# A change to a kernel

A Trainium2 kernel in raw Bass. Each change is traced through the code before it is run; then its result is given, and at the end why.

## The inputs

From the reference program:

~~~python
D_MODEL = 1024
BATCH = 1
SEQ = 256
DEPTH = 2
N_MIXERS = 2
N_HGRN_LAYERS = (DEPTH + 1) // 2
N_DSA_LAYERS = DEPTH // 2
HGRN_EXPAND = 128
HGRN_HEADS = D_MODEL // HGRN_EXPAND
HGRN_DK = HGRN_EXPAND
HGRN_DV = D_MODEL // HGRN_HEADS
HGRN_CHUNK = 32
ATT_HEADS = 16
ATT_HEAD_DIM = D_MODEL // ATT_HEADS
ATT_KV_HEADS = 2
ATT_GROUP = ATT_HEADS // ATT_KV_HEADS
IDX_HEADS = 8
IDX_HEAD_DIM = 64
TOPK_MAX = 256
Q_BLOCK = 128
DSA_SPLITS = (ATT_HEADS * ATT_HEAD_DIM, ATT_KV_HEADS * ATT_HEAD_DIM, ATT_KV_HEADS * ATT_HEAD_DIM,
              IDX_HEADS * IDX_HEAD_DIM, IDX_HEAD_DIM, IDX_HEADS)
DSA_IN_WIDTH = sum(DSA_SPLITS)
REL_BUCKETS = 32
REL_MAX_DIST = 128
D_FF = 2816
CONV_WIDTH = 3
EPS = 1e-6
NEG_BIG = -1e30
TINY = 1e-30
N_EVEN = (DEPTH + 1) // 2
N_ODD = DEPTH // 2
N_NORMS = 6
D_FF_2 = ((8 * D_MODEL // 3 + 127) // 128) * 128
FFN_RES = 0.5
SB_HEADS = 8
SB_HEAD_DIM = 64
SB_WIDTH = SB_HEADS * SB_HEAD_DIM
SB_BLOCK = 128
CONV_CH = D_MODEL // 2
def setup_inputs(seed=0):
    out = dict(first_inputs(seed))
    for name, value in second_inputs(seed + 1).items():
        if name != "x":
            out[name + "_2"] = value
    return out
def setup_inputs(seed=0):
    import zlib
    import numpy as np
    out = dict(_drawn_inputs(seed))
    spreads = {}
    factors = {'gla_b_gate_2': 8.0}
    for name, (base, spread) in spreads.items():
        noise = np.random.default_rng([zlib.crc32(name.encode()), seed]).standard_normal(out[name].shape)
        drawn = base * np.exp(spread * noise) if base else spread * noise
        out[name] = __import__('jax').numpy.asarray(drawn.astype(out[name].dtype))
    for name, factor in factors.items():
        out[name] = (out[name] * factor).astype(out[name].dtype)
    return out
~~~

## The kernel

This version passes the check below. Parts that the changes do not touch are left out, as marked.

~~~python
from contextlib import ExitStack
import math
import numpy as np
import concourse.bass as bass
from concourse import mybir
F32 = mybir.dt.float32
F32R = mybir.dt.float32r
BF16 = mybir.dt.bfloat16
U8 = mybir.dt.uint8
ALU = mybir.AluOpType
ACT = mybir.ActivationFunctionType
AX_X = mybir.AxisListType.X
P = 128
D = 1024
SEQ = 256
NTB = SEQ // P
NK = D // P
FF = 2816
SLAB = 256
NF = FF // SLAB
RING = 4
EPS = 1e-6
# ... lines 23 to 39 left out
IDENT, CAUSAL, STRICT, TRI, ONES, ONEHOT, ZEROS = 0, 128, 256, 384, 512, 640, 1024
CONST_COLS = ZEROS + 512
# ... lines 42 to 65 left out
    def __call__(self, sem, more=1):
        self.n[sem] = self.n.get(sem, 0) + more
        return self.n[sem]
class Uses:
    def __init__(self):
        self.uses = [0] * RING
        self.dmas = [0] * RING
    def take(self, slot, dmas=1):
# ... lines 74 to 77 left out
    def skip(self, slot, n):
        self.uses[slot] += n
        self.dmas[slot] += 16 * n
def build(nc, A, out):
    with ExitStack() as ctx:
        def sb(name, shape, dt=F32):
            return ctx.enter_context(nc.sbuf_tensor(name, shape, dt))
        def sem(name):
            return ctx.enter_context(nc.semaphore(name))
        raw = [sb(f"raw{s}", [P, 2048]) for s in range(RING)]
        w_hi = [sb(f"w_hi{s}", [P, 2048], F32R) for s in range(RING)]
        w_lo = [sb(f"w_lo{s}", [P, 2048], F32R) for s in range(RING)]
# ... lines 90 to 92 left out
        xn = sb("xn", [P, NTB, D])
        g_hi = sb("g_hi", [P, 2, SEQ], F32R)
        g_lo = sb("g_lo", [P, 2, SEQ], F32R)
        const = sb("const", [P, CONST_COLS])
        level_mask = sb("level_mask", [P, len(LEVELS), P], U8)
        cols = sb("cols", [P, 640])
        small = sb("small", [P, 160])
        arena = sb("arena", [P, 16384])
        ps = ctx.enter_context(nc.psum_tensor("ps", [P, 8, 512], F32))
# ... lines 102 to 104 left out
        ssq = small[:, 0:2]
        ms = small[:, 2:4]
        std = small[:, 4:6]
        rstd = small[:, 6:8]
# ... lines 109 to 131 left out
        gain_row = words(15360, 1024)
        bias_x = words(8192, 16 * 256).rearrange("p (h c) -> p h c", h=ATT_HEADS)
        row_of, row_src, n_rows = {}, [], 0
        for name, src in [
            ("attn_norm", A["attn_norm"].rearrange("l (c p) -> (l c) p", p=P)),
            ("ffn_norm", A["ffn_norm"].rearrange("l (c p) -> (l c) p", p=P)),
            ("hgrn_gate_norm", A["hgrn_gate_norm"]),
            ("hgrn_lower_bounds", A["hgrn_lower_bounds"].rearrange("l (c p) -> (l c) p", p=P)),
            ("norm_g_2", A["norm_g_2"].rearrange("l g (c p) -> (l g c) p", p=P)),
# ... lines 141 to 165 left out
        raw_full = [sem(f"raw_full{s}") for s in range(RING)]
        hi_done = [sem(f"hi_done{s}") for s in range(RING)]
        slab_ready = [sem(f"slab_ready{s}") for s in range(RING)]
        slab_used = [sem(f"slab_used{s}") for s in range(RING)]
# ... lines 170 to 176 left out
        h_ready = sem("h_ready")
        rms_sq, rms_ms, rms_std = sem("rms_sq"), sem("rms_ms"), sem("rms_std")
# ... lines 179 to 184 stand in the diff
        silu_done = [sem(f"silu_done{b}") for b in range(2)]
        gt_done = [sem(f"gt_done{b}") for b in range(2)]
        gt_hi = [sem(f"gt_hi{b}") for b in range(2)]
        g_ready = sem("g_ready")
        dve_step = sem("dve_step")
# ... lines 190 to 209 left out
        def row_slab(w, r0):
            return w[bass.ds(r0, SLAB), :].rearrange("(c p) n -> p c n", p=P)
        def raw_cols(s, a=0, n=SLAB):
            return raw[s][:, :].rearrange("p (c n) -> p c n", c=NK)[:, :, a:a + n]
        def raw_rows(s):
            return raw[s][:, :].rearrange("p (c n) -> p c n", c=2)
# ... lines 216 to 218 left out
        FFNS = [ffn_w[0], ffn_w[1], ffn1_w[0], ffn2_w[0], ffn1_w[1], ffn2_w[1]]
# ... lines 220 to 258 left out
        def _(sp):
            ring = Uses()
            def load(slot, pieces):
                u, _ = ring.take(slot, len(pieces))
                sp.wait_ge(slab_ready[slot], u + 1)
                for dst, src in pieces:
                    sp.dma_start(dst, src).then_inc(raw_full[slot], 16)
            def load_four_columns(w, c0, n, stride=RING * SLAB):
                with sp.Fori(0, n) as i:
                    for s in range(RING):
                        sp.wait_ge(slab_ready[s], i + (ring.uses[s] + 1))
                        sp.dma_start(raw_cols(s), col_slab(w, i * stride + (c0 + s * SLAB))).then_inc(raw_full[s], 16)
# ... lines 271 to 275 left out
            def load_ffn(f):
                up, down = FFNS[f]
                load(0, [(raw_cols(0), col_slab(up, 0))])
                load(1, [(raw_cols(1), col_slab(up, FF))])
                with sp.Fori(0, NF - 1) as i:
                    sp.wait_ge(slab_ready[0], i + (ring.uses[0] + 1))
                    sp.dma_start(raw_cols(0), col_slab(up, i * SLAB + SLAB)).then_inc(raw_full[0], 16)
                    sp.wait_ge(slab_ready[1], i + (ring.uses[1] + 1))
                    sp.dma_start(raw_cols(1), col_slab(up, i * SLAB + (FF + SLAB))).then_inc(raw_full[1], 16)
                    sp.wait_ge(slab_ready[2], i + (ring.uses[2] + 1))
# ... lines 286 to 292 stand in the diff
            for s in range(RING):
                load(s, [(raw_cols(s), col_slab(dsa_in, s * SLAB))])
            k0, k1 = (dsa_in[:, DSA_K + 64 * j:DSA_K + 64 * j + 64].rearrange("(c p) n -> p c n", p=P) for j in range(2))
            ki = dsa_in[:, DSA_KI:DSA_KI + 64].rearrange("(c p) n -> p c n", p=P)
            load(0, [(raw_cols(0, 64 * j, 64), k) for j, k in enumerate([k0, k0, k1, k1])])
            load(1, [(raw_cols(1), col_slab(dsa_in, DSA_QI))])
            load(2, [(raw_cols(2), col_slab(dsa_in, DSA_QI + SLAB))])
            load(3, [(raw_cols(3, 0, 64), ki), (raw_cols(3, 64, 64), ki), (raw_cols(3, P, P), col_slab(dsa_in, DSA_V, P))])
# ... lines 301 to 314 left out
            sp.wait_ge(h_ready, 2 * 11)
# ... lines 316 to 318 left out
        def _(pool):
            ring = Uses()
            def low(slot, u):
                pool.wait_ge(hi_done[slot], u + 1)
                pool.tensor_tensor(w_lo[slot][:, :], raw[slot][:, :], w_hi[slot][:, :].bitcast(F32), ALU.subtract)\
                    .then_inc(slab_ready[slot], 1)
            def low_one(slot):
                u, _ = ring.take(slot)
                low(slot, u)
            def low_four(n):
                with pool.Fori(0, n) as i:
                    for s in range(RING):
                        low(s, i + ring.uses[s])
                for s in range(RING):
                    ring.skip(s, n)
            def low_ffn():
# ... lines 335 to 345 stand in the diff
            low_one(0)
            low_four(1)
# ... lines 348 to 350 left out
            low_one(0)
            low_one(1)
# ... lines 353 to 356 left out
            low_one(0)
            low_four(1)
            low_ffn()
        @block.scalar
# ... lines 361 to 366 stand in the diff
                consts += 16
            def link(ins):
                ins.then_inc(act_step, 1)
                act.wait_ge(act_step, want(act_step))
            def high(slot, u, full):
                act.wait_ge(raw_full[slot], full)
                act.wait_ge(slab_used[slot], u + 1)
                act.activation(w_hi[slot][:, :], raw[slot][:, :], ACT.Copy).then_inc(hi_done[slot], 1)
            def high_one(slot, dmas=1):
                high(slot, *ring.take(slot, dmas))
            def high_four(n):
                with act.Fori(0, n) as i:
                    for s in range(RING):
# ... lines 380 to 390 stand in the diff
                        act.wait_ge(turned, want(turned))
# ... lines 392 to 404 stand in the diff
                q0 = f * NF
                def up_done(b, i):
                    if b == 0:
                        act.wait_ge(up_half, i + (q0 + 1))
                    else:
                        act.wait_ge(slab_used[1], i + (b1 - 1 + 2))
                def start_gate(b, i):
                    up_done(b, i)
                    bank = ps[:, 4 + b, :]
# ... lines 414 to 420 left out
                    else:
                        act.activation(ff_s[:, b, :], bank[:, 0:SEQ], ACT.Silu).then_inc(silu_done[b], 1)
                def conv_silu(b, i):
                    act.wait_ge(conv_done[b], i + (f_conv * NF + 1))
                    act.activation(ff_s[:, b, :], ff_c[:, b, 0, :], ACT.Silu).then_inc(silu_done[b], 1)
                def split(b, i):
                    act.wait_ge(gt_done[b], i + (q0 + 2))
                    if b == 0:
# ... lines 429 to 435 stand in the diff
                    if conv:
                        conv_silu(0, i)
                    if not last:
# ... lines 439 to 458 stand in the diff
            for p0, t, k, src in row_src:
                fetch(rows[p0:p0 + k, t, :], src)
            fetch(rel_bias_sb[0:BUCKETS, :], A["rel_bias"])
            high_one(0)
# ... lines 463 to 474 left out
            def linear_attention(H):
                e, cross = la["e"], la["cross"]
                act.wait_ge(la_q, want(la_q))
                act.activation(la["qt"], la["q"], ACT.Copy)
                act.activation(la["kt"], la["k"], ACT.Copy).then_inc(la_init, 1)
                for m in LEVELS + [P]:
                    act.wait_ge(la_diff, want(la_diff))
                    act.activation(e, e, ACT.Exp).then_inc(la_exp, 1)
                act.wait_ge(la_scores, want(la_scores, 8 * (H // 2) + H // 4))
                act.activation(cross[:, 0:H * P], ps[:, 0:H // 4, :].rearrange("p b n -> p (b n)"), ACT.Copy)\
                    .then_inc(la_cross, 1)
                act.wait_ge(la_out, want(la_out))
# ... lines 487 to 489 left out
                act.wait_ge(la_ms, want(la_ms))
                act.activation(head_std[:, 0:2 * H], head_ms[:, 0:2 * H], ACT.Sqrt).then_inc(la_std, 1)
# ... lines 492 to 523 left out
            for tb in range(NTB):
                S = (tb + 1) * P
# ... lines 526 to 532 left out
            def exps(n):
                S = (n // ATT_HEADS + 1) * P
# ... lines 535 to 537 left out
            def copy_turned(n):
                S = (n // ATT_HEADS + 1) * P
# ... lines 540 to 552 left out
            high_one(0)
            high_one(1)
            norm("ffn_norm", 1, 3)
            ffn(True, 1, 1)
            def fetch_gain(src):
                act.dma_start(gain_row, src.unsqueeze(0).broadcast_to([P, D])).then_inc(gain_in, 16)
            def pre(l, g, updates):
                norm("norm_g_2", l * 6 + g, updates)
# ... lines 561 to 568 stand in the diff
                act.wait_ge(h_ready, 2 * updates)
                fetch_gain(A["norm_g_2"][l, 1])
# ... lines 571 to 577 stand in the diff
                high_one(3)
                act.wait_ge(h_ready, 2 * updates)
                fetch_gain(A["norm_g_2"][l, 3])
                if l == 0:
                    hyb = hyb_views()
                    high_four(1)
                    high_one(0)
                    high_one(1)
# ... lines 586 to 611 left out
                    act.activation(ln_std, ln_mv.rearrange("p (b s) -> p b s", s=2)[:, :, 1], ACT.Sqrt).then_inc(cv_std, 1)
# ... lines 613 to 619 left out
                else:
# ... lines 621 to 634 left out
                    link(act.activation(la["e"], la["x"], ACT.Abs))
                    link(act.activation(la["e"], la["e"], ACT.Exp, scale=-1.0))
                    act.activation(la["e"], la["e"], ACT.Ln, bias=1.0).then_inc(gate_ln, 1)
                    linear_attention(GLA_HEADS)
# ... lines 639 to 645 stand in the diff
                fetch_gain(A["norm_g_2"][l, 5])
                ffn(False, 0, 3 + 2 * l)
# ... lines 648 to 654 stand in the diff
            used, want = [0] * RING, Tally()
            def link(ins):
                ins.then_inc(dve_step, 1)
                dve.wait_ge(dve_step, want(dve_step))
            def flat(bank, n=1):
                return ps[:, bank:bank + n, :].rearrange("p b n -> p (b n)")
            def copy_products(n, at, parts=None):
                for j in range(n):
                    s = j % RING
                    used[s] += 1
                    dve.wait_ge(slab_used[s], used[s] + 1)
                    dst, src = arena[:, at + j * 512:at + j * 512 + 512], ps[:, 4 + s, :]
                    if parts is not None:
                        dst, src = dst[0:parts[0], 0:parts[1]], src[0:parts[0], 0:parts[1]]
                    dve.tensor_copy(dst, src).then_inc(proj_free, 1)
            def copy_four(n, at):
                with dve.Fori(0, n) as i:
                    for s in range(RING):
                        dve.wait_ge(slab_used[s], i + (used[s] + 2))
# ... lines 674 to 684 stand in the diff
                        dve.wait_ge(x_hi_done, want(x_hi_done, 2))
# ... lines 686 to 717 stand in the diff
                            def tap(g, k):
                                shift = 2 - k
                                c = i * 2 + (row_of["ffn_conv_w"] + f_conv * 132 + k * 44 + g * 22 + b)
                                dst = ff_c[:, b, g, shift:SEQ]
                                return dve.scalar_tensor_tensor(dst, bank[:, g * SEQ:g * SEQ + SEQ - shift],
                                                                cols[:, bass.ds(c, 1)], dst, ALU.mult, ALU.add)
                            dve.wait_ge(conv_in[b], i + (f_conv * NF + 1))
                            tap(0, 1).then_inc(tap_done[b], 1)
                            tap(1, 1).then_inc(tap_done[b], 1)
                            dve.wait_ge(tap_done[b], i * 2 + (f_conv * NF * 2 + 2))
                            tap(0, 0)
                            tap(1, 0).then_inc(conv_done[b], 1)
                    for b in range(2):
# ... lines 731 to 734 left out
                        dve.tensor_tensor(ff_g[:, b, :], ff_s[:, b, :], up, ALU.mult).then_inc(gt_done[b], 1)
                    for b in range(2):
# ... lines 737 to 744 stand in the diff
                banks = H // 2
                def halves(t, m):
                    v = t.rearrange("p (n two m) -> p n two m", two=2, m=m)
                    return v[:, :, 0, :], v[:, :, 1, :]
                def differences(m):
# ... lines 750 to 753 left out
                    dve.tensor_tensor(e_lo, r, b_lo, ALU.subtract).then_inc(la_diff, 1)
# ... lines 755 to 762 left out
                for n in range(banks):
                    dve.wait_ge(la_scores, want(la_scores))
                    ins = dve.tensor_tensor(by_head(scores, n), by_head(flat(n), 0),
                                            ident.unsqueeze(1).broadcast_to([P, 4, P]), ALU.mult)
                ins.then_inc(la_masked, 1)
                dve.wait_ge(la_init, want(la_init))
                for n, m in enumerate(levels):
                    dve.wait_ge(la_exp, want(la_exp))
                    lo, up = 0, 1
                    dve.tensor_tensor(halves(qt, m)[up], halves(q, m)[up], halves(e, m)[up], ALU.mult)
                    dve.tensor_tensor(halves(kt, m)[lo], halves(k, m)[lo], halves(e, m)[lo], ALU.mult).then_inc(la_factors, 1)
                    if n + 1 < len(levels):
                        dve.wait_ge(la_factors, want(la_factors))
# ... lines 776 to 794 left out
                for tb in range(NTB):
                    for hd in range(H):
                        c = hd * dv
                        ins = dve.scalar_tensor_tensor(
# ... lines 799 to 803 left out
            def low_of_banks(n):
                for b in range(n):
                    dve.wait_ge(x_hi_done, want(x_hi_done))
                    dve.tensor_tensor(x_lo[:, 2 * b:2 * b + 2, :].rearrange("p c t -> p (c t)"), ps[:, 4 + b, :],
                                      x_hi[:, 2 * b:2 * b + 2, :].bitcast(F32).rearrange("p c t -> p (c t)"), ALU.subtract)\
                        .then_inc(x_ready, 1)
            for s in range(RING):
                dve.sem_inc(slab_ready[s], 1)
                dve.sem_inc(slab_used[s], 1)
            for b in range(2):
                dve.sem_inc(gt_done[b], 1)
            dve.sem_inc(proj_free, RING)
# ... lines 816 to 818 left out
            dve.tensor_tensor(lb_a, lb_col, lb_col, ALU.subtract).then_inc(lb_step, 1)
# ... lines 820 to 828 left out
            for hd in range(HG_HEADS):
                f, k = (la[n][:, hd * SEQ:hd * SEQ + SEQ] for n in "fk")
                dve.tensor_scalar(f, f, one_minus_lb[:, hd:hd + 1], lb[:, hd:hd + 1], ALU.mult, ALU.add)
                ins = dve.tensor_scalar(k, k, one_minus_lb[:, hd:hd + 1], None, ALU.mult)
            link(ins)
# ... lines 834 to 836 left out
            dve.tensor_tensor(la["f"], la["f"], la["ln2"], ALU.add).then_inc(la_q, 1)
            dve.wait_ge(la_q, 1)
# ... lines 839 to 848 stand in the diff
            copy_products(1, 4096, (P, 2 * IDX_HEADS))
            dve.wait_ge(proj_free, 4 + 16 + 9)
            dve.tensor_scalar(words(2048, 512), words(2048, 512), 64 ** -0.5, None, ALU.mult).then_inc(at_k, 1)
            link(dve.tensor_scalar(dsa["w_scaled"], dsa["w"], IDX_HEADS ** -0.5 * 64 ** -0.5, None, ALU.mult))
            for tb in range(NTB):
                S = (tb + 1) * P
                score = dsa["score"][:, tb, 0:S]
                diag = dsa["score"][:, tb, S - P:S]
                for hd in range(IDX_HEADS):
# ... lines 858 to 861 left out
                    if hd == 0:
                        dve.tensor_scalar(score, r, w, None, ALU.mult).then_inc(ix_acc, 1)
                    else:
                        dve.wait_ge(ix_acc, n)
                        dve.scalar_tensor_tensor(score, r, w, score, ALU.mult, ALU.add).then_inc(ix_acc, 1)
                dve.wait_ge(ix_acc, n + 1)
                link(dve.tensor_tensor(diag, diag, const[:, CAUSAL:CAUSAL + P], ALU.add))
                rest, src = dsa["rest"][:, 0:S], score
                for _ in range(TOP_K // 8):
                    link(dve.max(top8, src))
                    link(dve.match_replace(rest, top8, src, TAKEN))
                    src = rest
# ... lines 874 to 878 left out
            def logits(n):
                S = (n // ATT_HEADS + 1) * P
                slot = n % 4
# ... lines 882 to 886 left out
                dve.tensor_scalar(att_neg[:, slot:slot + 1], att_max[:, slot:slot + 1], -1.0, None, ALU.mult).then_inc(at_max, 1)
            def normalise(n):
                S = (n // ATT_HEADS + 1) * P
                slot = n % 4
                dve.wait_ge(at_exp, n + 1)
                link(dve.reciprocal(att_inv[:, slot:slot + 1], att_sum[:, slot:slot + 1]))
                a = dsa["a"][:, slot, 0:S]
                dve.tensor_scalar(a, a, att_inv[:, slot:slot + 1], None, ALU.mult).then_inc(at_p, 1)
            for n in range(UNITS + 1):
                if n < UNITS:
                    logits(n)
                if n >= 1:
# ... lines 899 to 912 stand in the diff
                ffn(False, 0, 2 + 2 * l)
                add_normed_product(True)
                norm("norm_g_2", l * 6 + 2)
                if l == 0:
# ... lines 917 to 922 left out
                    dve.tensor_scalar(hyb["k_all"], hyb["k_all"], 64 ** -0.5, None, ALU.mult).then_inc(sb_k, 1)
# ... lines 924 to 928 left out
                    def convolve(n):
                        for _ in range(n):
# ... lines 931 to 933 left out
                            src, dst, w = hyb["pad"][:, c, k:k + SEQ], hyb["co"][:, c, :], col("conv_dw_w_2", k * 4 + c)
                            if k == 0:
                                dve.tensor_scalar(dst, src, w, col("conv_dw_b_2", c), ALU.mult, ALU.add).then_inc(cv_tap, 1)
                            else:
                                dve.wait_ge(cv_tap, want(cv_tap))
                                dve.scalar_tensor_tensor(dst, src, w, dst, ALU.mult, ALU.add).then_inc(cv_tap, 1)
# ... lines 940 to 962 left out
                    for tb in range(NTB):
                        dve.tensor_scalar(xn[:, tb, 0:512], ps[:, 6 + tb, :], ln_mv[:, 2 * tb:2 * tb + 1], ln_rstd[:, tb:tb + 1],
                                          ALU.subtract, ALU.mult).then_inc(cv_norm, 1)
                    for c in range(4):
                        dve.wait_ge(x_hi_done, want(x_hi_done))
                        dve.tensor_tensor(x_lo[:, 4 + c, :], hyb["cs"][:, c, :], x_hi[:, 4 + c, :].bitcast(F32), ALU.subtract)\
                            .then_inc(x_ready, 1)
                else:
# ... lines 971 to 975 left out
                    dve.tensor_scalar(la["q"], la["q"], P ** -0.5, None, ALU.mult).then_inc(la_q, 1)
# ... lines 977 to 986 left out
        def _(pe):
            used, want = [0] * RING, Tally()
            products = 0
            def three(out_ap, a, b, start, stop):
                (a_hi, a_lo), (b_hi, b_lo) = a, b
                pe.matmul(out_ap, a_hi, b_hi, start=start, stop=False, skip_group_check=True)
                pe.matmul(out_ap, a_hi, b_lo, start=False, stop=False, skip_group_check=True)
                return pe.matmul(out_ap, a_lo, b_hi, start=False, stop=stop, skip_group_check=True)
            def weights(s, a, n):
# ... lines 996 to 1003 stand in the diff
                for tb in range(NTB):
                    for k in range(NK):
# ... lines 1006 to 1023 stand in the diff
            def project(how, s):
                nonlocal products
                pe.wait_ge(slab_ready[s], used[s] + 2)
                pe.wait_ge(proj_free, products + 1)
# ... lines 1028 to 1033 stand in the diff
                if from_banks:
                    pe.wait_ge(xn_ready, want(xn_ready, NTB))
                for tb in range(NTB):
                    if not from_banks:
                        pe.wait_ge(xn_ready, want(xn_ready))
                    for c in range(NK):
                        at = c % 2 * SEQ + tb * P
                        ins = pe.transpose(ps[:, 4 + c // 2, at:at + P], xn[:, tb, c * P:c * P + P], ident)
                        if tb == NTB - 1 and c % 2 == 1:
                            ins.then_inc(turned, 1)
# ... lines 1044 to 1088 stand in the diff
                    ins = pe.matmul(ps[:, n // 4, n % 4 * P:n % 4 * P + P], k, q, start=True, stop=True, skip_group_check=True)
                    if n % 4 == 3:
                        ins.then_inc(la_scores, 1)
# ... lines 1092 to 1094 left out
                pe.wait_ge(la_q, want(la_q))
                block_scores(la["k"], la["q"])
                for m in LEVELS:
                    pe.wait_ge(la_factors, want(la_factors))
                    pe.wait_ge(la_masked, want(la_masked))
                    block_scores(la["kt"], la["qt"])
                pe.wait_ge(la_factors, want(la_factors))
                pe.wait_ge(la_masked, want(la_masked))
# ... lines 1103 to 1105 left out
                pe.wait_ge(la_cross, want(la_cross))
# ... lines 1107 to 1120 left out
                k = min(P, n_rows - t * P)
                ins = pe.transpose(ps[:, t // 4, t % 4 * P:t % 4 * P + k], rows[0:k, t, :], ident[0:k, 0:k])
            ins.then_inc(rows_turned, 1)
# ... lines 1124 to 1131 stand in the diff
            turn(from_banks=True)
            x_split()
            project_out()
# ... lines 1135 to 1142 stand in the diff
                features(s, 4 + s, 0, P, 0)
                return tokens(s, 4 + s, P, P, SEQ)
# ... lines 1145 to 1148 left out
            for tb in range(NTB):
                S = (tb + 1) * P
# ... lines 1151 to 1160 left out
            pe.wait_ge(ix_relu, NTB * IDX_HEADS)
            def queries_keys(n):
                tb, hd = divmod(n, ATT_HEADS)
                S = (tb + 1) * P
# ... lines 1165 to 1197 left out
            x_split(4)
            project_out()
            turn()
            ffn(1)
            for l in range(2):
# ... lines 1203 to 1212 stand in the diff
                    def stick_logits(hd):
                        a, c = hd % 2 * 64, hd // 2
                        q, k = hyb["q"][a:a + 64, c, :], hyb["k"][a:a + 64, c, :]
                        bank = ps[:, hd % 4, :]
                        if hd >= 4:
                            pe.wait_ge(sb_w, hd - 3)
                        pe.matmul(bank[:, 0:SEQ], k[:, 0:P], q, start=True, stop=False, skip_group_check=True)
                        pe.matmul(bank[:, SEQ:SEQ + P], k[:, P:SEQ], q[:, P:SEQ], start=False, stop=False, skip_group_check=True)
# ... lines 1221 to 1224 left out
                    def stick_rest(hd):
                        pe.wait_ge(sb_sp, hd + 1)
                        bank, sp_ = ps[:, hd % 4, :], hyb["sp"][:, hd % 2, :]
# ... lines 1228 to 1254 left out
                    pe.wait_ge(cv_norm, NTB)
                    for c in range(4):
                        for tb in range(NTB):
                            at = c % 2 * SEQ + tb * P
                            ins = pe.transpose(ps[:, 2 + c // 2, at:at + P], xn[:, tb, c * P:c * P + P], ident)
                        if c % 2 == 1:
                            ins.then_inc(cv_back, 1)
# ... lines 1262 to 1268 stand in the diff
                    pe.wait_ge(proj_free, 4 + 16 + 9 + 10 + 13)
                    for c in range(4):
# ... lines 1271 to 1274 left out
                    linear_attention(la, GLA_HEADS, SLAB)
# ... lines 1276 to 1299 left out
~~~

## The check

Each version is built for the chip and then run in the instruction-level simulator with its race detector on. The run must end, and the outputs must be finite and agree with the reference within bounds. A version can fail by a data race, a semaphore race, a deadlock, NaN or inf, wrong values, a read of memory that it has not written, or a refusal by the build. The simulator fills memory that was never written with NaN and refuses most reads of bytes that still belong to an earlier tile. The race detector takes semaphore waits and drains, with what follows from them, as order. Queue order serves between TensorE's matmuls and transposes, except in the row-tile case below; on another engine it does not order a compute instruction's write after an earlier compute instruction's read, whatever the distance. It also counts as data races, when nothing orders them, two engines on one PSUM bank and 32-partition quadrant, reads included; two matmuls from different row tiles of one tiling mode into one bank and quadrant; and two Pool instructions in which different Q7 cores both read or both write the same 16 partitions, the cores being counted from each operand's start partition. A wait on an engine's compute instruction covers its earlier compute instructions. Most reads of SBUF or PSUM bytes last written under another tensor's name are refused, padding included.

## Change 1, to the kernel above

~~~diff
--- before.py
+++ after.py
@@ -179,6 +179,7 @@
         xn_ready, turned, x_hi_done, x_ready = sem("xn_ready"), sem("turned"), sem("x_hi_done"), sem("x_ready")
         proj_free = sem("proj_free")
         up_half = sem("up_half")
+        half_done = sem("half_done")
         conv_in = [sem(f"conv_in{b}") for b in range(2)]
         tap_done = [sem(f"tap_done{b}") for b in range(2)]
         conv_done = [sem(f"conv_done{b}") for b in range(2)]
@@ -286,7 +287,7 @@
                     sp.dma_start(raw_rows(2), row_slab(down, i * SLAB)).then_inc(raw_full[2], 16)
                 for s in range(3):
                     ring.skip(s, NF - 1)
-                load(2, [(raw_rows(2), row_slab(down, (NF - 1) * SLAB))])
+                load(3, [(raw_rows(3), row_slab(down, (NF - 1) * SLAB))])
             load_four_columns(hgrn_in, 0, 4)
             load_out(hgrn_out)
             load_ffn(0)
@@ -335,11 +336,11 @@
                 low_one(0)
                 low_one(1)
                 with pool.Fori(0, NF - 1) as i:
-                    for s in range(3):
+                    for s in range(2):
                         low(s, i + ring.uses[s])
                 for s in range(3):
                     ring.skip(s, NF - 1)
-                low_one(2)
+                low_one(3)
             low_four(5)
             low_ffn()
             low_four(2)
@@ -361,6 +362,7 @@
         def _(act):
             ring, want = Uses(), Tally()
             consts = 0
+            products_done = 4 + 0
             def fetch(dst, src):
                 nonlocal consts
                 act.dma_start(dst, src).then_inc(const_in, 16)
@@ -380,11 +382,15 @@
                         high(s, i + ring.uses[s], i * 16 + (ring.dmas[s] + 16))
                 for s in range(RING):
                     ring.skip(s, n)
-            def rms(src):
+            def rms(src, ready):
+                act.activation(small[:, 152:153], const[:, ZEROS:ZEROS + 1], ACT.Sqrt)
                 for tb in range(NTB):
+                    ready(tb)
                     act.activation(xn[:, tb, :], src(tb), ACT.Square, accum_out=ssq[:, tb:tb + 1]).then_inc(rms_sq, 1)
-                act.wait_ge(rms_ms, want(rms_ms))
-                act.activation(std, ms, ACT.Sqrt).then_inc(rms_std, 1)
+                    act.wait_ge(rms_ms, want(rms_ms))
+                    act.activation(std[:, tb:tb + 1], ms[:, tb:tb + 1], ACT.Sqrt).then_inc(rms_std, 1)
+            def rms_residual(updates):
+                rms(lambda tb: h[:, tb, :], lambda tb: act.wait_ge(h_ready, 2 * updates - 1 + tb) if updates else None)
             def split_turned(gains):
                 for c in range(NK):
                     if c % 2 == 0:
@@ -392,13 +398,17 @@
                     act.activation(x_hi[:, c, :], ps[:, 4 + c // 2, c % 2 * SEQ:c % 2 * SEQ + SEQ], ACT.Copy,
                                    scale=gains[c]).then_inc(x_hi_done, 1)
             def norm(name, i, updates):
-                if updates:
-                    act.wait_ge(h_ready, 2 * updates)
-                rms(lambda tb: h[:, tb, :])
+                rms_residual(updates)
                 split_turned([col(name, i * NK + c) for c in range(NK)])
-            def rms_product(slot):
-                act.wait_ge(slab_used[slot], ring.uses[slot] + 1)
-                rms(lambda tb: ps[:, 2 * tb:2 * tb + 2, :].rearrange("p b n -> p (b n)"))
+            def product_done(tb):
+                if tb == 0:
+                    act.wait_ge(half_done, products_done + 1)
+                else:
+                    act.wait_ge(slab_used[3], ring.uses[3] + 1)
+            def rms_product():
+                nonlocal products_done
+                rms(lambda tb: ps[:, 2 * tb:2 * tb + 2, :].rearrange("p b n -> p (b n)"), product_done)
+                products_done += 1
             def ffn(conv, f_conv, f):
                 b0, b1, b2 = ring.uses[0], ring.uses[1], ring.uses[2]
                 m0, m1, m2 = ring.dmas[0], ring.dmas[1], ring.dmas[2]
@@ -429,7 +439,9 @@
                         act.wait_ge(slab_used[2], i + (b2 + 1))
                     act.activation(g_hi[:, b, :], ff_g[:, b, :], ACT.Copy).then_inc(gt_hi[b], 1)
                 def body(i, last):
-                    if not last:
+                    if last:
+                        high_one(3)
+                    else:
                         high(0, i + b0, i * 16 + (m0 + 16))
                     start_gate(0, i)
                     start_gate(1, i)
@@ -439,20 +451,15 @@
                         high(1, i + b1, i * 16 + (m1 + 16))
                     if conv:
                         conv_silu(1, i)
+                    split(0, i)
+                    split(1, i)
                     if not last:
-                        split(0, i)
-                        split(1, i)
                         high(2, i + b2, i * 16 + (m2 + 16))
-                    else:
-                        high(2, i + b2, i * 16 + (m2 + 16))
-                        split(0, i)
-                        split(1, i)
                 with act.Fori(0, NF - 1) as i:
                     body(i, False)
                 body(NF - 1, True)
-                ring.skip(0, NF - 1)
-                ring.skip(1, NF - 1)
-                ring.skip(2, NF)
+                for s in range(3):
+                    ring.skip(s, NF - 1)
             fetch(h[:, :, :], A["x"][0].rearrange("(b p) d -> p b d", p=P))
             fetch(const[:, :], A["shape_const"])
             fetch(masks_in, A["level_masks"])
@@ -561,8 +568,7 @@
             high_one(0)
             high_one(1)
             fetch_gain(A["final_norm"])
-            act.wait_ge(h_ready, 2 * 4)
-            rms(lambda tb: h[:, tb, :])
+            rms_residual(4)
             updates = 5
             for l in range(2):
                 pre(l, 0, updates)
@@ -571,7 +577,7 @@
                 ffn(False, 0, 2 + 2 * l)
                 high_one(0)
                 high_one(1)
-                rms_product(2)
+                rms_product()
                 updates += 1
                 pre(l, 2, updates)
                 high_one(2)
@@ -639,7 +645,7 @@
                     split_turned([col("gla_norm_g_2", c % 2) for c in range(NK)])
                 high_one(0)
                 high_one(1)
-                rms_product(3)
+                rms_product()
                 updates += 1
                 pre(l, 4, updates)
                 act.wait_ge(h_ready, 2 * updates)
@@ -648,7 +654,7 @@
                 if l == 0:
                     high_one(0)
                     high_one(1)
-                rms_product(2)
+                rms_product()
                 updates += 1
         @block.vector
         def _(dve):
@@ -674,11 +680,15 @@
                         dve.tensor_copy(arena[:, bass.ds(i * 2048 + (at + s * 512), 512)], ps[:, 4 + s, :]).then_inc(proj_free, 1)
                 for s in range(RING):
                     used[s] += n
-            def inverse_rms(width):
-                dve.wait_ge(rms_sq, want(rms_sq, NTB))
-                dve.tensor_scalar(ms, ssq, 1.0 / width, EPS, ALU.mult, ALU.add).then_inc(rms_ms, 1)
+            def inverse_rms(tb, half=False):
+                one = slice(tb, tb + 1)
+                dve.wait_ge(rms_sq, want(rms_sq))
+                dve.tensor_scalar(ms[:, one], ssq[:, one], 1.0 / D, EPS, ALU.mult, ALU.add).then_inc(rms_ms, 1)
                 dve.wait_ge(rms_std, want(rms_std))
-                link(dve.reciprocal(rstd, std))
+                link(dve.reciprocal(rstd[:, one], std[:, one]))
+                if half:
+                    link(dve.tensor_scalar(rstd[:, one], rstd[:, one], 0.5, None, ALU.mult))
+                return rstd[:, one]
             def split_turned(gains):
                 for c in range(NK):
                     if c % 2 == 0:
@@ -686,32 +696,32 @@
                     dve.scalar_tensor_tensor(x_lo[:, c, :], ps[:, 4 + c // 2, c % 2 * SEQ:c % 2 * SEQ + SEQ], gains[c],
                                              x_hi[:, c, :].bitcast(F32), ALU.mult, ALU.subtract).then_inc(x_ready, 1)
             def norm(name, i):
-                inverse_rms(D)
                 for tb in range(NTB):
-                    dve.tensor_scalar(xn[:, tb, :], h[:, tb, :], rstd[:, tb:tb + 1], None, ALU.mult).then_inc(xn_ready, 1)
+                    r = inverse_rms(tb)
+                    dve.tensor_scalar(xn[:, tb, :], h[:, tb, :], r, None, ALU.mult).then_inc(xn_ready, 1)
                 split_turned([col(name, i * NK + c) for c in range(NK)])
-            def add_product(slot):
-                dve.wait_ge(slab_used[slot], used[slot] + 1)
+            def product_done(tb):
+                if tb == 0:
+                    dve.wait_ge(half_done, want(half_done))
+                else:
+                    dve.wait_ge(slab_used[3], used[3] + 1)
+            def add_product():
                 for tb in range(NTB):
+                    product_done(tb)
                     dve.tensor_tensor(h[:, tb, :], h[:, tb, :], flat(2 * tb, 2), ALU.add).then_inc(h_ready, 1)
             def add_normed_product(half):
-                inverse_rms(D)
-                if half:
-                    link(dve.tensor_scalar(rstd, rstd, 0.5, None, ALU.mult))
+                want(half_done)
                 dve.wait_ge(gain_in, want(gain_in, 16))
                 for tb in range(NTB):
-                    dve.scalar_tensor_tensor(xn[:, tb, :], flat(2 * tb, 2), rstd[:, tb:tb + 1], gain_row, ALU.mult, ALU.mult)\
-                        .then_inc(dve_step, 1)
-                n = want(dve_step, NTB)
-                for tb in range(NTB):
-                    dve.wait_ge(dve_step, n - 1 + tb)
+                    r = inverse_rms(tb, half)
+                    link(dve.scalar_tensor_tensor(xn[:, tb, :], flat(2 * tb, 2), r, gain_row, ALU.mult, ALU.mult))
                     dve.tensor_tensor(h[:, tb, :], h[:, tb, :], xn[:, tb, :], ALU.add).then_inc(h_ready, 1)
             def out_used():
                 for s in range(RING):
                     used[s] += 1
             def ffn(conv, f_conv, f):
                 q0 = f * NF
-                with dve.Fori(0, NF) as i:
+                def body(i, last):
                     if conv:
                         for b in range(2):
                             bank = ps[:, 4 + b, :]
@@ -737,8 +747,17 @@
                         dve.wait_ge(gt_hi[b], i + (q0 + 1))
                         dve.tensor_tensor(g_lo[:, b, :], ff_g[:, b, :], g_hi[:, b, :].bitcast(F32), ALU.subtract)\
                             .then_inc(g_ready, 1)
-                for s in range(3):
-                    used[s] += NF
+                    if not last:
+                        dve.wait_ge(hi_done[2], i + (used[2] + 1))
+                        dve.tensor_tensor(w_lo[2][:, :], raw[2][:, :], w_hi[2][:, :].bitcast(F32), ALU.subtract)\
+                            .then_inc(slab_ready[2], 1)
+                with dve.Fori(0, NF - 1) as i:
+                    body(i, False)
+                body(NF - 1, True)
+                used[0] += NF
+                used[1] += NF
+                used[2] += NF - 1
+                used[3] += 1
             def linear_attention(la, H, dv, gains):
                 q, k, qt, kt, b, e = la["q"], la["k"], la["qt"], la["kt"], la["b"], la["e"]
                 scores = la["scores"]
@@ -839,10 +858,10 @@
             dve.wait_ge(bias_out, 16)
             linear_attention(la, HG_HEADS, P, [col("hgrn_gate_norm")] * NK)
             out_used()
-            add_product(3)
+            add_product()
             norm("ffn_norm", 0)
             ffn(True, 0, 0)
-            add_product(2)
+            add_product()
             norm("attn_norm", 1)
             dsa = dsa_views()
             copy_products(8, 0)
@@ -899,14 +918,14 @@
                     normalise(n - 1)
             low_of_banks(4)
             out_used()
-            add_product(3)
+            add_product()
             norm("ffn_norm", 1)
             ffn(True, 1, 1)
-            add_product(2)
-            inverse_rms(D)
+            add_product()
             dve.wait_ge(gain_in, want(gain_in, 16))
             for tb in range(NTB):
-                dve.scalar_tensor_tensor(h[:, tb, :], h[:, tb, :], rstd[:, tb:tb + 1], gain_row, ALU.mult, ALU.mult)\
+                r = inverse_rms(tb)
+                dve.scalar_tensor_tensor(h[:, tb, :], h[:, tb, :], r, gain_row, ALU.mult, ALU.mult)\
                     .then_inc(h_ready, 1)
             for l in range(2):
                 norm("norm_g_2", l * 6)
@@ -996,8 +1015,10 @@
                 return w_hi[s][:, a:a + n], w_lo[s][:, a:a + n]
             def acts(k, a=0, n=SEQ):
                 return x_hi[:, k, a:a + n], x_lo[:, k, a:a + n]
-            def features(s, bank, a, n, at):
+            def features(s, bank, a, n, at, fresh=None):
                 for k in range(NK):
+                    if fresh is not None:
+                        pe.wait_ge(x_ready, fresh + max(k + 1, 2 * (bank - 4) + 2))
                     ins = three(ps[0:n, bank, at:at + SEQ], weights(s, k * SLAB + a, n), acts(k), k == 0, k == NK - 1)
                 return ins
             def tokens(s, bank, a, n, at):
@@ -1006,18 +1027,18 @@
                         ins = three(ps[:, bank, at + tb * n:at + tb * n + n], acts(k, tb * P, P), weights(s, k * SLAB + a, n),
                                     k == 0, k == NK - 1)
                 return ins
-            def feature_slab(s):
-                features(s, 4 + s, 0, P, 0)
+            def feature_slab(s, fresh=None):
+                features(s, 4 + s, 0, P, 0, fresh)
                 return features(s, 4 + s, P, P, SEQ)
             def token_slab(s):
                 return tokens(s, 4 + s, 0, SLAB, 0)
-            def project_four(how, n):
+            def project_four(how, n, fresh=None):
                 nonlocal products
                 with pe.Fori(0, n) as i:
                     for s in range(RING):
                         pe.wait_ge(slab_ready[s], i + (used[s] + 2))
                         pe.wait_ge(proj_free, i * RING + (products + s + 1))
-                        how(s).then_inc(slab_used[s], 1)
+                        (how(s) if s or fresh is None else how(s, fresh)).then_inc(slab_used[s], 1)
                 for s in range(RING):
                     used[s] += n
                 products += n * RING
@@ -1028,6 +1049,8 @@
                 how(s).then_inc(slab_used[s], 1)
                 used[s] += 1
                 products += 1
+            def x_new():
+                return want(x_ready, NK) - NK
             def x_split(n=NK):
                 pe.wait_ge(x_ready, want(x_ready, n))
             def turn(from_banks=False):
@@ -1044,45 +1067,51 @@
             def project_out():
                 for s in range(RING):
                     pe.wait_ge(slab_ready[s], used[s] + 2)
-                    for kk in range(2):
-                        k = 2 * s + kk
-                        for tb in range(NTB):
+                    for tb in range(NTB):
+                        for kk in range(2):
+                            k = 2 * s + kk
                             for half in range(2):
                                 ins = three(ps[:, 2 * tb + half, :], acts(k, tb * P, P), weights(s, kk * D + half * 512, 512),
                                             k == 0, k == NK - 1)
+                        if s == RING - 1 and tb == 0:
+                            ins.then_inc(half_done, 1)
                     ins.then_inc(slab_used[s], 1)
                     used[s] += 1
             def ffn(f):
                 q0 = f * NF
-                x_split()
                 z = zeros.bitcast(BF16)
                 for bank in range(4):
                     pe.matmul(ps[:, bank, :], z[:, 0:P], z[:, 0:512], start=True, stop=False, skip_group_check=True)
                 def up(i, ahead):
                     pe.wait_ge(slab_ready[0], i + (used[0] + 2 + ahead))
+                    fresh = None if ahead else x_new()
                     for b in range(2):
                         pe.wait_ge(gt_done[b], i + (q0 + 1 + ahead))
-                        ins = features(0, 4 + b, b * P, P, 0)
+                        ins = features(0, 4 + b, b * P, P, 0, fresh)
                     ins.then_inc(slab_used[0], 1)
                     pe.wait_ge(slab_ready[1], i + (used[1] + 2 + ahead))
                     features(1, 4, 0, P, SEQ).then_inc(up_half, 1)
                     features(1, 5, P, P, SEQ).then_inc(slab_used[1], 1)
-                def down(i):
-                    pe.wait_ge(slab_ready[2], i + (used[2] + 2))
+                def down(s, u, i, last):
+                    pe.wait_ge(slab_ready[s], u + 2)
                     pe.wait_ge(g_ready, i * 2 + (2 * q0 + 2))
-                    for b in range(2):
-                        for tb in range(NTB):
+                    for tb in range(NTB):
+                        for b in range(2):
                             for half in range(2):
                                 a = (g_hi[:, b, tb * P:tb * P + P], g_lo[:, b, tb * P:tb * P + P])
-                                ins = three(ps[:, 2 * tb + half, :], a, weights(2, b * D + half * 512, 512), False, False)
-                    ins.then_inc(slab_used[2], 1)
+                                ins = three(ps[:, 2 * tb + half, :], a, weights(s, b * D + half * 512, 512), False, last and b == 1)
+                        if last and tb == 0:
+                            ins.then_inc(half_done, 1)
+                    ins.then_inc(slab_used[s], 1)
                 up(0, 0)
                 with pe.Fori(0, NF - 1) as i:
                     up(i, 1)
-                    down(i)
-                down(NF - 1)
-                for s in range(3):
-                    used[s] += NF
+                    down(2, i + used[2], i, False)
+                down(3, used[3], NF - 1, True)
+                used[0] += NF
+                used[1] += NF
+                used[2] += NF - 1
+                used[3] += 1
             def linear_attention(la, H, dv):
                 banks = H // 2
                 def scores(n, k, q):
@@ -1124,8 +1153,7 @@
             pe.matmul(ps[0:ATT_HEADS, 2, 0:DISTS], rel_bias_sb[0:BUCKETS, :], const[0:BUCKETS, ONEHOT:ONEHOT + DISTS],
                       start=True, stop=True).then_inc(bias_vec_done, 1)
             turn()
-            x_split()
-            project_four(feature_slab, 2)
+            project_four(feature_slab, 2, x_new())
             project_four(token_slab, 2)
             la = hgrn_views()
             linear_attention(la, HG_HEADS, P)
@@ -1135,8 +1163,7 @@
             turn()
             ffn(0)
             turn()
-            x_split()
-            project_four(feature_slab, 1)
+            project_four(feature_slab, 1, x_new())
             for s in range(3):
                 project(feature_slab, s)
             def index_keys_and_values(s):
@@ -1203,10 +1230,9 @@
                 turn()
                 ffn(2 + 2 * l)
                 turn()
-                x_split()
                 if l == 0:
                     hyb = hyb_views()
-                    project_four(feature_slab, 2)
+                    project_four(feature_slab, 2, x_new())
                     project(token_slab, 0)
                     project(token_slab, 1)
                     pe.wait_ge(sb_k, 1)
@@ -1262,7 +1288,7 @@
                     x_split(6)
                 else:
                     la = gla_views()
-                    project_four(feature_slab, 1)
+                    project_four(feature_slab, 1, x_new())
                     project_four(token_slab, 2)
                     project(lambda s: features(s, 4 + s, 0, GATE_RANK, 0), 0)
                     pe.wait_ge(gate_in, 16)
~~~

### Trace

1. The hunks in order.
 - New semaphore `half_done`.
 - SP: the last down slab goes to slot 3 instead of slot 2.
 - Pool: the ffn loop lowers slots 0 and 1 only, then `low_one(3)`.
 - ACT: `products_done`; `rms` per token block with a dummy Sqrt into `small[:, 152:153]`; `rms_residual`; `product_done`; the ffn's last trip starts with `high_one(3)`.
 - DVE: `inverse_rms(tb)`, `norm`, `add_product` and `add_normed_product` per block; ffn lowers slot 2 itself, with its last trip peeled.
 - PE: `fresh` waits on `x_ready` inside `features`; `project_out` and `down` reordered by `tb` with `half_done`; x_split is gone before the ffn and the feature projections.

2. Slot counts per ffn, NF = 11. SP loads slots 0 and 1 once plus 10 times, slot 2 ten times, slot 3 once: 11, 11, 10, 1. ACT has `high_one(0)` and `high_one(1)` before, ten `high` on slots 0, 1 and 2 with `ring.skip(s, NF - 1)`, and `high_one(3)`: the same. Pool has `low_one(0)`, `low_one(1)`, ten each, the skip of 10 on slot 2, and `low_one(3)`: the same, with slot 2 served by DVE. DVE and PE add NF, NF, NF-1, 1. The counts agree.

3. DVE's lowering of slot 2. It waits `hi_done[2]` at `i + (used[2] + 1)`. hi_done starts at 0, so with U earlier uses trip 0 needs U+1, trip 5 needs U+6 and trip 9 needs U+10, which are exactly ACT's ten highs. ACT's `high` waited `slab_used[2]`, so PE's reads of `w_lo[2]` are over. SP refills `raw[2]` only after `slab_ready[2]`, which DVE raises after reading it. Operands are fp32 SBUF, with the bitcast that Pool used; they are legal on DVE. Some updates of DVE's `used` after the residual mixers lie in left-out lines; the copies that wait on `slab_used` in l = 1 depend on the same counters.

4. Does `slab_ready[2]` now race, with Pool and DVE both raising it? DVE's first increment in an ffn follows `hi_done[2]`, which follows `raw_full[2]`, which SP started only after `slab_ready[2]` had Pool's last increment. The next Pool increment follows DVE's last one by the same chain. Every pair is ordered, so no wait can be met by a different increment.

5. Deadlock in the ffn loop? At trip i DVE ends waiting for ACT's `high(2)`. That stands after `split(0, i)` and `split(1, i)`, which need `gt_done` of trip i, already raised earlier in the same DVE body. `high(2)` also needs `slab_used[2]` from down(i-1), which needs trip i-1's lowering and `g_ready`, both past. PE's up(i+1) comes before down(i) and needs `gt_done` of trip i and slots 0 and 1, whose `high` ACT issues before the splits. At trip 10, `high_one(3)` needs SP's load(3). SP reaches it after load 2 of i = 9, which needs DVE's lowering of trip 8. No cycle appears.

6. The last split waits `slab_used[2]` at 10 + b2 + 1. Slot 2 reaches 1 + b2 + 10 after down(9), so it is met exactly, and down(9) has finished reading `g_hi` and `g_lo`. In the next ffn, trip 0 is not gated on the slot 3 use through `slab_used[2]`. Is the last down's read of `g_hi` then open? ACT and DVE pass `slab_used[3]` in `product_done(1)`, directly or through `h_ready` and rms_sq, before the next ffn. Closed.

7. `half_done`: PE raises it once per project_out and once per ffn. Four come before the residual layers (hgrn out, ffn 0, attention out, ffn 1), so `products_done = 4 + 0` and the first wait is for 5. There are three per layer, matching three `rms_product` calls. DVE's four `add_product` calls wait for 1 to 4; later `want(half_done)` only counts. ACT's `ring.uses[3] + 1` is right after an ffn (its slot 3 use is taken inside) and after an out projection, since only slots 0 and 1 are taken ahead.

8. PSUM overlap at the half. In project_out at s = 3, tb 0 ends with k = 7 on both halves of banks 0 and 1; PE then writes banks 2 and 3 only. The last `down` does the same, with stop on b == 1. ACT or DVE reads banks 0 and 1 meanwhile. In `add_normed_product`, DVE reads banks 0 and 1 after rms_sq, so ACT has finished there; ACT's next read is banks 2 and 3. No bank meets two engines. The Trainium skill's PSUM page makes exactly the bank and quadrant the unit of collision.

9. The ffn's zeroing matmuls no longer follow x_split. Could DVE or ACT still read banks 0 to 3? `turn()` first waits both `xn_ready` increments. DVE raises these after `add_product` or `add_normed_product`, and after rms_sq, which covers ACT's Square reads. Ordered.

10. The `fresh` waits. For bank 4, k = 0 and 1 wait base + 2, k = 4 waits base + 5 and k = 7 waits base + 8. Bank 4 held transposed chunks 0 and 1, both read by ACT and DVE by base + 2. Chunks 2 to 7 lie in banks 5 to 7, which PE does not write until base + 8. `x_ready` for k covers `x_hi` too, since DVE waited `x_hi_done`. In project_four only s = 0 takes `fresh`; its second features call, in bank 4, follows base + 8. `x_new()` is taken once per product, so the tally stays.

11. Statistics per block. ACT raises rms_sq for tb 0, waits rms_ms, writes `std[:, 0]`, then does tb 1; DVE mirrors it. No cross wait: DVE's tb 0 needs nothing from tb 1. In the following norm ACT waits `2 * updates - 1 + tb`, so h and xn of that block are finished: the `h_ready` instruction is the add that reads `xn[:, tb, :]`. ACT may then overwrite `xn[:, 0, :]` while DVE works on `xn[:, 1, :]`. DVE's later write of `xn[:, 0, :]` follows rms_sq.

12. Rewrites on DVE itself. `ms[tb]` was read by ACT before rms_std. `rstd[tb]` is read by a linked instruction in add_normed_product; in norm and the final norm later rewrites follow rms_sq waits whose chains include xn_ready or h_ready. The in-place h of the final norm follows ACT's Square by rms_sq. Final updates: 7 and 8 awaited, 9 and 10 raised, and layer 0 starts with updates 5. Closed.

13. The dummy Sqrt. It reads `const`, loaded by `fetch(const[:, :], ...)` on the counter shared with h; the wait before the first norm is in left-out lines, but a sound wait for h on that shared count must cover the const fetch as well. Its input is a zero column, so no NaN. `small` has 160 columns, so 152 is in bounds. Successive writes are separated by rms_ms waits. Whether another name uses column 152 lies in left-out lines.

14. Weighing: no count, bank or rewrite is left open in the printed lines. The riskiest new access is PE writing bank 4 while ACT and DVE still read the transposes; `fresh + max(k + 1, 2 * (bank - 4) + 2)` closes it. Next is DVE raising `slab_ready[2]`, closed by SP's wait before each reload. What remains is column 152 and left-out counters. The forecast is a pass.

Verdict before the run: it passes the check (chance of passing: 86 in 100).

### Result

The version passed the check.

## Why change 1 passed

A near version failed with a data race:

~~~text
PsumBankConflict: PSUM bank conflict (core 0): PE WRITE(ps) and the earlier DVE READ(ps) both use PSUM bank 4, partitions 0-31, and nothing orders them: the earlier instruction is DVE instruction #14 and engine PE is only synchronized with DVE instructions through #13.
[cut]
~~~

From that version to this one:

~~~diff
--- before.py
+++ after.py
@@ -1019,5 +1019,5 @@
                 for k in range(NK):
                     if fresh is not None:
-                        pe.wait_ge(x_ready, fresh + k + 1)
+                        pe.wait_ge(x_ready, fresh + max(k + 1, 2 * (bank - 4) + 2))
                     ins = three(ps[0:n, bank, at:at + SEQ], weights(s, k * SLAB + a, n), acts(k), k == 0, k == NK - 1)
                 return ins
~~~

The risky place is the first matmul of a projection or of an ffn's up product. It writes bank 4, where `turn` put the transposes, while ACT and DVE may still be splitting them. `split_turned` reads chunk c from `ps[:, 4 + c // 2, ...]`, so bank 4 holds chunks 0 and 1.

The near version waited for `fresh + k + 1`. At k = 0 that is one new `x_ready`, which covers DVE's read of chunk 0 only. PE could then write bank 4 while DVE read chunk 1. The message fits: PE was ordered through DVE instruction #13 but not #14. That these are chunks 0 and 1 is inferred from the code, since the message names the bank, the partitions, the engines and the instruction numbers, but no chunk.

`max(k + 1, 2 * (bank - 4) + 2)` makes k = 0 in bank 4 wait for base + 2, after both reads. DVE splits a pair only after two `x_hi_done`, so ACT's reads are covered too. Chunks 2 to 7 lie in banks 5 to 7; PE reaches those after the k = 7 wait at base + 8.

The rule is stated in the check and in the Trainium skill's PSUM page: two engines must not use one bank and quadrant at once, whatever the columns. No chip run is shown.

The trace in hindsight. The forecast was right. Step 10 decided it: it found chunks 0 and 1 in bank 4 and recounted the waits as base + 2, base + 5 and base + 8, and the near version's message confirms that this was the place to fear. Step 13 rested on left-out lines: the wait that covers `const` before the dummy Sqrt, and whether another name uses column 152 of `small`. Step 3 likewise left some updates of `used` unseen. The pass settles these for this check only; it shows nothing about a chip.

To carry over. When a wait for a whole set of chunks is split into one wait per chunk, and the consumer writes the PSUM bank that held them, check that its first write waits for every reader of that bank, not only for its own operand.
